# A change to a kernel

A Trainium2 kernel in raw Bass. Each change is traced through the code before it is run; then its result is given, and at the end why.

## The inputs

From the reference program:

~~~python
D_MODEL = 1024
BATCH = 1
SEQ = 128
DEPTH = 2
DEC_BATCH = 1
DEC_SEQ = 512
PAST_LEN = 128
GRID_W = 64
N_BRANCH = 4
BR_W = 256
MLA_H = 4
MLA_NOPE = 64
MLA_ROPE = 32
MLA_V = 64
MLA_Q_LORA = 256
MLA_KV_LORA = 128
GDN_H = 4
GDN_DK = 64
GDN_DV = 64
GDN_CHUNK = 64
SHORT_K = 3
HY_W = 256
HY_BANDS = 16
HY_EMB = 1 + 2 * HY_BANDS
HY_FH = 64
HY_SLOW_DECAY = math.log(1e-2) / 1.5
HY_FAST_DECAY = math.log(1e-2) / 0.3
DA_H = 4
DA_DK = 32
DA_DV = 64
D_FF = 4 * D_MODEL
ROPE_BASE = 10000.0
Q_BLOCK = 128
EPS = 1e-6
IN_SPLITS = (MLA_Q_LORA, MLA_KV_LORA, MLA_ROPE,
             GDN_H * GDN_DK, GDN_H * GDN_DK, GDN_H * GDN_DV, GDN_H * GDN_DV, 2 * GDN_H, 2 * GDN_H,
             3 * HY_W,
             DA_H * 2 * DA_DK, DA_H * 2 * DA_DK, DA_H * DA_DV,
             N_BRANCH * D_MODEL)
kernel_name = 'hybrid_diffusion_prefix_trunk'
~~~

The reference program's inputs, by name, type and shape:

~~~text
x_prompt: float32 [1, 128, 1024]
x_sample: float32 [1, 512, 1024]
cache_mla_ckv: float32 [1, 2, 128, 128]
cache_mla_kpe: float32 [1, 2, 128, 32]
cache_diff_k: float32 [1, 2, 128, 4, 2, 32]
cache_diff_v: float32 [1, 2, 128, 4, 64]
state_gdn: float32 [1, 2, 2, 4, 64, 64]
c: float32 [1, 1024]
c_ctx: float32 [1024]
w_ada: float32 [2, 1024, 6144]
b_ada: float32 [2, 6144]
norm_mix_w: float32 [2, 1024]
norm_mlp_w: float32 [2, 1024]
w_in: float32 [2, 1024, 7088]
mla_q_norm_w: float32 [2, 256]
mla_w_uq: float32 [2, 256, 384]
mla_kv_norm_w: float32 [2, 128]
mla_w_ukv: float32 [2, 128, 512]
gdn_conv_w: float32 [2, 3, 768]
gdn_a_log: float32 [2, 2, 4]
gdn_dt_bias: float32 [2, 2, 4]
gdn_norm_w: float32 [2, 64]
hy_conv_w: float32 [2, 3, 768]
hy_conv_b: float32 [2, 768]
hy_f_w1: float32 [2, 33, 64]
hy_f_b1: float32 [2, 64]
hy_f_w2: float32 [2, 64, 64]
hy_f_b2: float32 [2, 64]
hy_f_w3: float32 [2, 64, 512]
hy_f_freq: float32 [2, 64]
hy_d: float32 [2, 256]
da_lq1: float32 [2, 32]
da_lk1: float32 [2, 32]
da_lq2: float32 [2, 32]
da_lk2: float32 [2, 32]
da_norm_w: float32 [2, 64]
w_branch: float32 [2, 4, 256, 1024]
w_out: float32 [2, 1024, 1024]
mlp_w1: float32 [2, 1024, 4096]
mlp_w2: float32 [2, 4096, 1024]
final_norm_w: float32 [1024]
~~~

## The kernel

This version passes the check below. Parts that the changes do not touch are left out, as marked.

~~~python
import math
from contextlib import ExitStack
import numpy as np
import concourse.bass as bass
from concourse import mybir
F32 = mybir.dt.float32
F32R = mybir.dt.float32r
ALU = mybir.AluOpType
ACT = mybir.ActivationFunctionType
AX = mybir.AxisListType
P = 128
D = 1024
KC = D // P
DEPTH = 2
LAT, CTX = 512, 128
T = LAT + CTX
NT = T // P
SEGS = ((0, LAT), (LAT, T))
HALF = T // 2
# ... lines 20 to 24 left out
RING = 4
N_EARLY, N_LATE = 16, 32
N_ADA = N_EARLY + N_LATE
N_WIN, N_GATE, N_OUT = 24, 32, 8
GROUPS = 4
N_GROUP = 2 * KC + N_EARLY // GROUPS
# ... lines 31 to 36 left out
B_MLP = B_OUT + N_OUT
N_BLOCKS = B_MLP + GROUPS * N_GROUP
PER_SLOT = N_BLOCKS // RING
def mlp_at(q):
    return B_MLP + q + (q + 2) // 4
# ... lines 42 to 44 left out
W_GATE, W_OUT, W_MLP = N_WIN, N_WIN + N_GATE, N_WIN + N_GATE + N_OUT
CV = LAT + CTX + 2
PAD = CV + 2
# ... lines 48 to 67 left out
QUART = LAT // 2
DFT, DFT_W = layout([("ce", 2 * 2 * QUART), ("co", 2 * 2 * QUART), ("ci", 2 * 2 * QUART), ("csp", 2 * CTX), ("win", NT * 512), ("z", T)])
# ... lines 70 to 76 stand in the diff
        self.sem, self.per_layer, self.base, self.unit = sem, per_layer, base, unit
    def nth(self, l, n):
        return self.sem, (l * self.per_layer + (self.base + n)) * self.unit
class Chain:
    def __init__(self, eng, sem, per_layer):
        self.eng, self.sem, self.per_layer, self.n, self.l = eng, sem, per_layer, 0, 0
    def link(self, ins):
        ins.then_inc(self.sem, 1)
        self.n += 1
        self.eng.wait_ge(self.sem, self.l * self.per_layer + self.n)
def trunk(nc, ins, outs, links):
    ctx = ExitStack()
    with ctx:
        def sb(name, shape):
            return ctx.enter_context(nc.sbuf_tensor(name, shape, F32))
        def signal(name, per_layer, base=0, unit=1):
            return Signal(ctx.enter_context(nc.semaphore(name)), per_layer, base, unit)
        def sbr(name, shape):
            return ctx.enter_context(nc.sbuf_tensor(name, shape, F32R))
        h_high = sbr("h_high", [P, KC, T])
        stage = sb("stage", [P, 2, PAD])
        mod = sb("mod", [P, 48, 2])
        mod_a = sb("mod_a", [P, 2, KC, 2])
        rows_kept = sb("rows_kept", [P, 2, P])
        ab_raw = rows_kept.rearrange("p c n -> p (c n)")[:, 0:NT * 16]
        gt_half = sb("gt_half", [P, KC, 2])
        cond = sb("cond_s", [P, KC, 2])
# ... lines 104 to 109 stand in the diff
        w_proj = sbr("w_proj_high", [P, 2, P])
        x_kept = nc.dram_tensor("x_kept", [P, KC, T], F32, kind="Internal").ap()
        ARENA = 22016
        with ExitStack() as mixer:
            h = mixer.enter_context(nc.sbuf_tensor("h_norm", [P, KC, T], F32))
            arena = mixer.enter_context(nc.sbuf_tensor("arena", [P, ARENA], F32))
            ring = mixer.enter_context(nc.sbuf_tensor("w_ring", [P, RING, 10, P], F32))
            par = mixer.enter_context(nc.sbuf_tensor("par", [P, PAR_W], F32))
            con = mixer.enter_context(nc.sbuf_tensor("con", [P, CON_W], F32))
            bout = mixer.enter_context(nc.sbuf_tensor("bout", [P, 4, 2, T], F32))
        FLOW = ARENA - 3 * KC * T - 4 * KC * P
        h_low = sbr("h_low", [P, KC, T])
        z_high = sbr("z_high", [P, KC, T])
        z_low = sbr("z_low", [P, KC, T])
        flow = sb("flow", [P, FLOW])
        w_high = sbr("w_high", [P, 2, KC, P])
        w_low = sbr("w_low", [P, 2, KC, P])
        x = sb("x_res", [P, KC, T])
        W_END = ARENA - KC * T
        ring_low = sbr("w_ring_low", [P, RING, 10, P])
# ... lines 130 to 135 stand in the diff
            a, w = PAR[name]
            return par[rows, a:a + w]
        def c_(name, rows=slice(0, P)):
            a, w = CON[name]
            return con[rows, a:a + w]
# ... lines 141 to 157 left out
        dft = cv(DFT_W)
# ... lines 159 to 172 left out
        def table(name):
            a, w = DFT[name]
            return dft[:, a:a + w]
        ce, co, ci = (table(n).rearrange("p (k c f) -> p k c f", k=2, c=2) for n in ("ce", "co", "ci"))
# ... lines 177 to 182 stand in the diff
        hspec = dft[:, at_win:at_win + 2048].rearrange("p (f s c n) -> p f s c n", f=2, s=2, c=2)
# ... lines 184 to 251 left out
        hid_sq = tg
# ... lines 253 to 257 left out
        ring_in = [signal(f"ring_in{j}", PER_SLOT, N_EARLY // RING, 16) for j in range(RING)]
# ... lines 259 to 264 stand in the diff
        mod_ready = signal("mod_ready", 2)
        residual = signal("residual_added", 40, 1)
        x_squared = signal("x_squared", 16)
# ... lines 268 to 276 stand in the diff
        filt_arg = signal("filt_arg", 2)
# ... lines 278 to 380 left out
        gate_act = signal("gate_act", N_GATE)
# ... lines 382 to 393 stand in the diff
        hid_ready = signal("hid_ready", 32)
# ... lines 395 to 398 left out
# ... lines 399 to 404 stand in the diff
            return psA[:, 0:2, :] if f == 0 else psD[:, 1].rearrange("p (b n) -> p b n", b=2)
# ... lines 406 to 434 left out
        def late_at(b, i):
            return psD[:, b, 960 + 2 * i:962 + 2 * i]
        def dense_banks(b):
# ... lines 438 to 443 stand in the diff
        block = ctx.enter_context(nc.Block())
        @block.sync
        def _(sp):
            sp.dma_start(cond[:], ins["cond"]).then_inc(cond_in.sem, 16)
            sp.dma_start(con[:, 0:CON_FIRST], ins["const"][:, 0:CON_FIRST]).then_inc(const_in.sem, 16)
# ... lines 449 to 479 left out
        def _(pool):
# ... lines 481 to 487 left out
            def low_part(l, n, slot, more=0):
                pool.wait_ge(w_high_in.sem, l * N_SPLIT + more + (n + 1))
                g.tensor_tensor(w_low[:, n % 2], ring[:, slot, 0:KC, :], w_high[:, n % 2].bitcast(F32),
                                ALU.subtract).then_inc(w_low_in.sem, 1)
            def projection_low(l, i):
                pool.wait_ge(*proj_high_in.nth(l, i + 1))
                at = 2 * i % RING
# ... lines 495 to 506 stand in the diff
# ... lines 507 to 646 left out
        def _(pe):
            mm = nc.tensor.matmul
            def split_part(out, par_, k, w_, x_, first=False, final=False):
                for s in range(2):
                    last = mm(out[:, s, 0:HALF], w_[:, par_, k, :], x_[:, k, s * HALF:(s + 1) * HALF], start=first,
                              stop=final)
                return last
# ... lines 654 to 670 left out
            def landed(l, place, turns=0):
                j = place % RING
                pe.wait_ge(ring_in[j].sem, (l * PER_SLOT + turns + ((N_EARLY + place) // RING + 1)) * 16)
# ... lines 674 to 682 left out
            def first_norm_sum():
                for c in range(KC):
                    pe.wait_ge(*x_squared.nth(0, c + 1))
                    for a, b in SEGS:
# ... lines 687 to 730 stand in the diff
                pe.nop().then_inc(block_done.sem, 1)
            def gate_input_rows(l):
                for part, src in enumerate((h_high, h_low)):
# ... lines 734 to 744 left out
            def hyena(l):
                flat = psA[0:64, 2:4, :].rearrange("p b n -> p (b n)")
                def windowed(tiles):
                    for t in tiles:
                        if t in (2, 3):
# ... lines 750 to 756 stand in the diff
                for a, b in SEGS:
# ... lines 758 to 1353 left out
            def mlp_group(l, g, start=False):
                def early(j):
                    landed(l, early_at(j), g * (N_GROUP // RING))
                    rows_of(psA[:, 1, 0:P], early_at(j) % RING, j, PACK).then_inc(block_done.sem, 1)
                def turn_early(j):
                    if j == PACK - 1:
                        turn_rows(l, psA[:, 0, bass.ds(g * (2 * PACK), 2 * PACK)], N_LATE, PACK, g)
# ... lines 1361 to 1369 stand in the diff
                    else:
                        pe.wait_ge(hid_relu.sem, l * 32 + g * 8 + (j - 1))
                    dense_split(dense_banks(j % 2), j % 2, h_high, h_low, (w_low_in.sem, weights_at(j)))
                    if j % 4 == 1:
                        early(j // 4)
                    if j % 4 == 2:
                        turn_early(j // 4)
                for m in range(KC):
                    pe.wait_ge(w_high_in.sem, weights_at(KC + m))
                    if m < 2:
                        pe.wait_ge(hid_relu.sem, l * 32 + g * 8 + (7 + m))
                    else:
                        pe.wait_ge(residual.sem, l * 40 + g * 8 + (1 + 8 + m - 1))
                    dense_split(dense_banks(m % 2), m % 2, z_high, z_low, (w_low_in.sem, weights_at(KC + m)),
                                (lambda k: (hid_ready.sem, l * 32 + g * 8 + (k + 1))) if m == 0 else None)
                    if m % 4 == 1:
                        early(2 + m // 4)
                    if m % 4 == 2:
                        turn_early(2 + m // 4)
# ... lines 1389 to 1403 left out
            for l in range(DEPTH):
# ... lines 1405 to 1410 left out
                mla(l)
# ... lines 1412 to 1422 stand in the diff
            chain = Chain(act, act_chain.sem, links[1])
            def evac(l, n, dst):
                act.wait_ge(*block_done.nth(l, n + 1))
                a(halves(dst), dense_banks(n % 2)[:, :, 0:HALF], ACT.Copy).then_inc(dense_out.sem, 1)
            def evac_apart(l, n, lat, ctx_):
                act.wait_ge(*block_done.nth(l, n + 1))
                src = dense_banks(n % 2)
                a(lat[:, 0:HALF], src[:, 0, 0:HALF], ACT.Copy)
                a(lat[:, HALF:LAT], src[:, 1, 0:LAT - HALF], ACT.Copy)
                a(ctx_, src[:, 1, LAT - HALF:HALF], ACT.Copy).then_inc(dense_out.sem, 1)
            def win_high(l, n):
                high_part(l, n, n)
# ... lines 1435 to 1442 stand in the diff
                act.wait_ge(ring_in[j].sem, (l * PER_SLOT + turns + ((N_EARLY + place) // RING + 1)) * 16)
                act.wait_ge(block_done.sem, l * N_BLOCKS + turns * RING + (RING + N_EARLY + place - back + 1))
                a(w_high[:, n % 2], ring[:, j, 0:KC, :], ACT.Copy).then_inc(w_high_in.sem, 1)
# ... lines 1446 to 1481 stand in the diff
# ... lines 1482 to 1512 left out
                def square(c):
                    act.wait_ge(*g_silu.nth(l, c + 1))
                    a(rn[:, c], qkv[:, c], ACT.Square).then_inc(qk_sq.sem, 1)
# ... lines 1516 to 1745 left out
            def mlp_high(l, q, g):
                high_part(l, mlp_at(q), W_MLP + q, g * (N_GROUP // RING), 2 if q < 2 else mlp_at(q) - mlp_at(q - 2))
            def mlp_group(l, g, made, at_end=False):
                for q in range(made, 1):
                    mlp_high(l, q, g)
# ... lines 1751 to 1772 stand in the diff
            act.wait_ge(cond_in.sem, 16)
            a(cond_t[:], cond[:], ACT.Tanh, scale=0.5).then_inc(cond_tanh.sem, 1)
# ... lines 1775 to 1786 stand in the diff
# ... lines 1787 to 1789 left out
# ... lines 1790 to 1803 stand in the diff
            v = nc.vector
            chain = Chain(dve, dve_chain.sem, links[0])
            link = chain.link
            def norm_scale(which, name):
                return v.scalar_tensor_tensor(out=mod_a[:, which], in0=mod[:, which * 24 + 8:which * 24 + 16],
# ... lines 1809 to 1836 stand in the diff
                i = n % 6
                if bias is None:
                    link(v.tensor_scalar(dst, st[:, 1:1 + CV], w[:, 3 * i + 1:3 * i + 2], None, ALU.mult))
# ... lines 1840 to 1857 left out
            def hyena(l):
                w, bias = p_("hcw"), p_("hcb")
                r = slice(0, 64)
                flat = psA[0:64, 2:4, :].rearrange("p b n -> p (b n)")[:, 0:T]
                def windowed(tiles):
                    for t in tiles:
# ... lines 1864 to 1866 left out
# ... lines 1867 to 1873 stand in the diff
                        sin_arg(l, 2, flat, p_("hb2", r), r)
# ... lines 1875 to 1880 stand in the diff
# ... lines 1881 to 2309 left out
            def mla(l):
# ... lines 2311 to 2331 left out
                for n in range(4):
                    dve.wait_ge(*d_rot_ps.nth(l, n + 1))
                    dst = (d_q if n < 2 else d_k)[:, n % 2, 0:LAT]
# ... lines 2335 to 2337 left out
                for n in range(5):
                    dve.wait_ge(*rot_ps.nth(l, n + 1))
                    dst = m_q[64:96, n - 1, 0:LAT] if n else kpe[64:96, 0:LAT]
# ... lines 2341 to 2353 left out
            def merge(l):
                for i in range(N_FLOW, N_GATE):
# ... lines 2356 to 2360 left out
                    v.scalar_tensor_tensor(out=halves(mt), in0=halves(tg[:, b]), scalar=1.0, in1=ps, op0=ALU.add, op1=ALU.mult)\
                        .then_inc(proj_used.sem, 1)
                    dve.wait_ge(*proj_used.nth(l, i + 1))
# ... lines 2364 to 2371 stand in the diff
                TAIL = (N_GATE - N_FLOW) // 2
# ... lines 2373 to 2380 left out
                norm_scale(1, "nmlp").then_inc(mod_ready.sem, 1)
                dve.wait_ge(*mod_ready.nth(l, 2))
            def sum_squares(l, c, at_end):
                n = at_end * (KC - 2) + c
# ... lines 2385 to 2391 stand in the diff
                        sum_squares(l, m - 1, 0)
# ... lines 2393 to 2398 stand in the diff
                mlp_group(l, GROUPS - 1, True)
            def mlp_group(l, g, at_end):
                def keep_early(j):
                    dve.wait_ge(block_done.sem,
                                l * N_BLOCKS + g * N_GROUP + (RING + N_EARLY + early_at(j) + 1))
                    keep_rows(psA[:, 1, 0:P], N_LATE)
                for j in range(KC):
                    dve.wait_ge(hid_square.sem, l * 32 + g * 8 + (j + 1))
                    v.tensor_copy(z_high[:, j], hid_sq[:, j % 2]).then_inc(hid_high.sem, 1)
                    dve.wait_ge(hid_high.sem, l * 32 + g * 8 + (j + 1))
                    v.tensor_tensor(z_low[:, j], hid_sq[:, j % 2], z_high[:, j].bitcast(F32), ALU.subtract)\
                        .then_inc(hid_ready.sem, 1)
# ... lines 2411 to 2421 stand in the diff
            v.scalar_tensor_tensor(out=cond_t[:], in0=cond_t[:], scalar=1.0, in1=cond[:], op0=ALU.add, op1=ALU.mult)\
                .then_inc(first_rows_in.sem, 1)
            dve.wait_ge(first_rows_in.sem, 1)
            v.tensor_scalar(cond_pad[:, :, 2 * PACK - 2:2 * PACK], cond_t[:], 0.5, None, ALU.mult).then_inc(residual.sem, 1)
            for i in range(N_EARLY // RING):
                dve.wait_ge(block_done.sem, RING + (i + 1) * RING)
                v.tensor_copy(first_rows[:, i * P:(i + 1) * P], psA[:, i, 0:P]).then_inc(first_rows_in.sem, 1)
# ... lines 2429 to 2439 stand in the diff
                dve.wait_ge(*turned_ps.nth(l, 0))
                link(v.tensor_tensor(mod[:, 0:16], psA[:, 0, 0:32].rearrange("p (m s) -> p m s", s=2),
# ... lines 2442 to 2448 stand in the diff
                mla(l)
# ... lines 2450 to 2459 stand in the diff
        "w_mlp": (DEPTH, GROUPS * 2 * KC, P, KC * P), "par": (DEPTH, P, PAR_W), "dft": (P, DFT_W)}
# ... lines 2461 to 2464 left out
    def put(dst, table, name, value, rows=slice(0, P)):
# ... lines 2466 to 2497 left out
    dft = np.zeros((P, DFT_W), np.float32)
    f = np.arange(QUART)
    halves = {}
    for name, n in (("ce", np.arange(0, LAT, 2)), ("co", np.arange(1, LAT, 2))):
        a = 2 * np.pi * ((n[:, None] * f[None]) % (2 * LAT)) / (2 * LAT)
        halves[name] = np.stack([np.cos(a), np.sin(a)], 1)
# ... lines 2504 to 2529 left out
    con, dft = constants()
# ... lines 2531 to 2596 left out
def build(nc):
    ins = {k: nc.dram_tensor(f"in_{k}", s, F32, kind="ExternalInput").ap() for k, s in SPEC.items()}
    outs = {k: nc.dram_tensor(f"out_{k}", s, F32, kind="ExternalOutput").ap() for k, s in OUTS.items()}
# ... lines 2600 to 2609 left out
    st = r["out_state"].reshape(DEPTH, 2, 64, 2, 2, 64).transpose(0, 3, 4, 1, 2, 5)
# ... lines 2611 to 2614 left out
~~~

## The check

Each version is built for the chip and then run in the instruction-level simulator with its race detector on. The run must end, and the outputs must be finite and agree with the reference within bounds. A version can fail by a data race, a semaphore race, a deadlock, NaN or inf, wrong values, a read of memory that it has not written, or a refusal by the build. The simulator fills memory that was never written with NaN and refuses most reads of bytes that still belong to an earlier tile.

## Change 1, to the kernel above

~~~diff
--- before.py
+++ after.py
@@ -70,7 +70,7 @@
 TWO_PI_HI = 6.28125
 TWO_PI_LO = 2 * math.pi - TWO_PI_HI
 ROUND = 12582912.0
-DVE_LINKS = 227
+DVE_LINKS = 235
 ACT_LINKS = 7
 class Signal:
     def __init__(self, sem, per_layer, base=0, unit=1):
@@ -104,6 +104,7 @@
         cond_pad = sb("cond_pad", [P, KC, 32 + 2 * (PACK - 1)])
         cond_t = sb("cond_t", [P, KC, 2])
         rs = sb("rs", [P, T])
+        shift_s = sb("shift_of_two_blocks", [P, 2, 2])
         lam_s = sb("lam_s", [P, 72])
         att_s = sb("att_s", [P, 240])
         q_pad_odd = sb("q_pad_odd", [P, 4, P])
@@ -130,6 +131,7 @@
         par_high = sbr("par_reused", [P, PAR_W])
         con_high = sbr("con_reused", [P, CON_W])
         bout_low = sbr("bout_low", [P, 4, 2, T])
+        sqs = bout.rearrange("p b c t -> p (b c) t")
         psD = ctx.enter_context(nc.psum_tensor("ps_dense", [P, 2, 1024], F32))
         psA = ctx.enter_context(nc.psum_tensor("ps_aux", [P, 4, 512], F32))
         def p_(name, rows=slice(0, P)):
@@ -177,6 +179,8 @@
         dcsp = table("csp").rearrange("p (c f) -> p c f", c=2)
         win = table("win").rearrange("p (t c) -> p t c", t=NT)
         zf = table("z")[0:33]
+        at_z = DFT["z"][0]
+        assert at_z + DFT["z"][1] == DFT_W
         at_win = DFT["win"][0]
         v_odd = flat_filt[:, 0:1024].rearrange("p (f c n) -> p f c n", f=2, c=2)
         vspec = flat_filt[:, 1024:2048].rearrange("p (s c n) -> p s c n", s=2, c=2)
@@ -259,6 +263,7 @@
         block_done = signal("block_done", N_BLOCKS, RING + N_EARLY)
         params_in = signal("params_and_tables_in", 2, 0, 16)
         dft_in = signal("dft_in", 1, 0, 16)
+        z_in = signal("filter_positions_in", 1, 0, 16)
         first_rows_in = signal("condition_and_first_rows_in", 0)
         rows_in = signal("modulation_rows_in", N_TURN)
         turned_ps = signal("modulation_turned_ps", N_TURN, N_EARLY // PACK)
@@ -268,9 +273,9 @@
         squares_in = signal("squares_summed", 2 * (KC - 2))
         sumsq_done = signal("sumsq_done", 2)
         rstd_ready = signal("rstd_ready", 2)
-        x_scaled = signal("x_scaled", 16)
-        h_ready = signal("h_ready", 16)
-        h_last = signal("context_columns_shifted", 16)
+        x_scaled = signal("x_and_unscaled_blocks_scaled", KC + 2)
+        h_shifted = signal("first_h_shifted", 0)
+        y_used = signal("unscaled_steps_done", 2 * KC)
         dense_out = signal("dense_out", N_WIN)
         conv_out = signal("conv_out", 12)
         filt_ps = signal("filt_ps", 2 + NT)
@@ -382,12 +387,11 @@
         proj_used = signal("proj_used", N_GATE)
         x_out = signal("x_kept_out", 1, 0, 16)
         x_back = signal("x_back", KC, 0, 16)
-        merged_high = signal("merged_high", KC)
         merged_ready = signal("merged_ready", KC)
         w_high_in = signal("w_high_ready", N_SPLIT)
         w_low_in = signal("w_low_ready", N_SPLIT)
-        h_high_in = signal("h_high_ready", 2 * KC)
-        h_split = signal("h_split", 2 * KC)
+        h_high_in = signal("unscaled_and_h_high_ready", 2 * KC)
+        h_low_in = signal("unscaled_and_h_low_ready", 2 * KC)
         hid_relu = signal("hid_relu", 32)
         hid_square = signal("hid_square", 32)
         hid_high = signal("hid_high", 32)
@@ -399,6 +403,20 @@
         dve_chain = signal("dve_chain", 0)
         act_chain = signal("act_chain", 0)
         held_waits = signal("held_waits", 0)
+        def norm_of(l, which):
+            return 2 * l + which
+        def y_high_of(l, which, c):
+            return h_high_in.nth(norm_of(l, which), c + 1)
+        def y_low_of(l, which, c):
+            return h_low_in.nth(norm_of(l, which), c + 1)
+        def h_high_of(l, which, c):
+            return h_high_in.nth(norm_of(l, which), KC + c + 1)
+        def h_low_of(l, which, c):
+            return h_low_in.nth(norm_of(l, which), KC + c + 1)
+        def y_step(l, which, n):
+            return y_used.nth(norm_of(l, which) - 1, n)
+        def block_scaled(l, which, b):
+            return x_scaled.nth(norm_of(l, which), KC + b + 1)
         def halves(ap):
             return ap.rearrange("p (s n) -> p s n", s=2)
         def spectrum(f):
@@ -438,6 +456,12 @@
             return psD[:, b, :].rearrange("p (s n) -> p s n", s=2)
         def aux_banks(b):
             return psA[:, 2 * b:2 * b + 2, :]
+        def sum_bank(l, which):
+            if l == 0 and which == 0:
+                return psD[:, 0, :]
+            b = 0 if which else 2
+            return psA[:, b:b + 2, :].rearrange("p b n -> p (b n)")
+        shift_bank = psA[:, 1, 400:404]
         def held(eng, *event):
             eng.wait_ge(*event)
             eng.nop().then_inc(held_waits.sem, 1)
@@ -495,12 +519,17 @@
                 g.tensor_tensor(ring_low[:, at, KC:KC + 2, :], ring[:, at, KC:KC + 2, :], w_proj[:].bitcast(F32), ALU.subtract)\
                     .then_inc(proj_low_in.sem, 1)
             for l in range(DEPTH):
+                if l:
+                    for n in range(2):
+                        low_part(l, n, n)
                 held(pool, *residual.nth(l, 0))
                 held(pool, *block_done.nth(l, 0))
-                pool.dma_start(dft, ins["dft"]).then_inc(dft_in.sem, 16)
-                for n in range(2):
-                    low_part(l, n, n)
-                held(pool, *x_scaled.nth(l, KC))
+                pool.dma_start(zf, ins["dft"][0:33, at_z:DFT_W]).then_inc(z_in.sem, 16)
+                pool.dma_start(dft[:, 0:at_z], ins["dft"][:, 0:at_z]).then_inc(dft_in.sem, 16)
+                if l == 0:
+                    for n in range(2):
+                        low_part(l, n, n)
+                held(pool, *x_scaled.nth(norm_of(l, 0), KC))
                 pool.dma_start(x_kept, x[:]).then_inc(x_out.sem, 16)
                 for n in range(2, 8):
                     low_part(l, n, n % RING)
@@ -687,44 +716,104 @@
                         last = mm(psD[:, 0, a:b], c_("ones"), h[:, c, a:b], start=c == 0, stop=c == KC - 1)
                 last.then_inc(sumsq_done.sem, 1)
             def norm_sum(l, at_end):
+                out = sum_bank(l + at_end, 1 - at_end)
                 pe.wait_ge(*squares_in.nth(l, (1 + at_end) * (KC - 2)))
                 for a, b in SEGS:
-                    mm(psD[:, 0, a:b], c_("ones"), h[:, KC - 2, a:b], start=True, stop=False)
+                    mm(out[:, a:b], c_("ones"), sqs[:, KC - 2, a:b], start=True, stop=False)
                 pe.wait_ge(*x_squared.nth(l, (2 + at_end) * KC))
                 for a, b in SEGS:
-                    last = mm(psD[:, 0, a:b], c_("ones"), h[:, KC - 1, a:b], start=False, stop=True)
+                    last = mm(out[:, a:b], c_("ones"), sqs[:, KC - 1, a:b], start=False, stop=True)
                 last.then_inc(sumsq_done.sem, 1)
             def filter_first(l):
                 pe.wait_ge(const_rest_in.sem, 32)
                 pe.wait_ge(*params_in.nth(l, 1))
-                pe.wait_ge(*dft_in.nth(l, 1))
+                pe.wait_ge(*z_in.nth(l, 1))
                 out = psA[0:64, 2:4, :].rearrange("p b n -> p (b n)")
                 for a, b in SEGS:
                     last = mm(out[:, a:b], p_("w1", slice(0, 33)), zf[:, a:b], start=True, stop=True)
                 last.then_inc(filt_ps.sem, 1)
-            def first_blocks(l, which):
-                n = W_MLP if which else 0
+            def first_blocks():
                 for kk in range(0, KC, 2):
                     for b in range(2):
                         if kk == 0:
-                            if which:
-                                pe.wait_ge(*residual.nth(l, 7 + b))
-                            pe.wait_ge(*w_low_in.nth(l, n + b + 1))
+                            pe.wait_ge(*w_low_in.nth(0, b + 1))
                         for k in (kk, kk + 1):
                             if b == 0:
-                                pe.wait_ge(*h_high_in.nth(l, which * KC + k + 1))
+                                pe.wait_ge(*h_high_of(0, 0, k))
                             split_part(dense_banks(b), b, k, w_high, h_high, k == 0)
                             split_part(dense_banks(b), b, k, w_low, h_high)
                 for b in range(2):
                     for k in range(KC):
                         if b == 0:
-                            pe.wait_ge(*h_split.nth(l, which * KC + k + 1))
-                        if which == 0 and b == 0 and k == 0:
-                            filter_first(l)
+                            pe.wait_ge(*h_low_of(0, 0, k))
+                        if b == 0 and k == 0:
+                            filter_first(0)
                         last = split_part(dense_banks(b), b, k, w_high, h_low, False, k == KC - 1)
                     last.then_inc(block_done.sem, 1)
+            def unscaled_blocks(l, which):
+                n = W_MLP if which else 0
+                pe.wait_ge(*mod_ready.nth(l, 1 + which))
+                if which:
+                    pe.wait_ge(*residual.nth(l, KC - 1))
+                for b in range(2):
+                    place = mlp_at(b) if which else b
+                    landed(l, place)
+                    for k in range(KC):
+                        last = mm(shift_bank[:, 2 * b:2 * b + 2], ring[:, place % RING, k, :],
+                                  mod[:, which * 24 + k, 0:2], start=k == 0, stop=k == KC - 1)
+                last.then_inc(y_used.sem, 1)
+                def rest_of_second(k):
+                    if k == 0:
+                        pe.wait_ge(*w_low_in.nth(l, n + 2))
+                    split_part(dense_banks(1), 1, k, w_low, h_high).then_inc(y_used.sem, 1)
+                for k in range(KC):
+                    if k == 2:
+                        if which:
+                            pe.wait_ge(*y_low_of(l, which, KC - 2))
+                        norm_sum(l if which else l - 1, 1 - which)
+                    pe.wait_ge(*y_high_of(l, which, k))
+                    for b in range(2):
+                        if k == 0:
+                            pe.wait_ge(*w_high_in.nth(l, n + b + 1))
+                            if not which:
+                                pe.wait_ge(*residual.nth(l - 1, 39 + b))
+                        split_part(dense_banks(b), b, k, w_high, h_high, k == 0)
+                        if b == 0:
+                            if k == 0:
+                                pe.wait_ge(*w_low_in.nth(l, n + 1))
+                            split_part(dense_banks(b), b, k, w_low, h_high)
+                    if k:
+                        rest_of_second(k - 1)
+                rest_of_second(KC - 1)
+                for b in range(2):
+                    for k in range(KC):
+                        if b == 0:
+                            pe.wait_ge(*y_low_of(l, which, k))
+                        last = split_part(dense_banks(b), b, k, w_high, h_low, False, k == KC - 1)
+                        if b == 1 and k < KC - 1:
+                            last.then_inc(y_used.sem, 1)
+                    last.then_inc(block_done.sem, 1)
+                    if b == 0 and not which:
+                        pe.wait_ge(*rstd_ready.nth(l, 1))
+                        filter_first(l)
+            def next_block(l, which, low_ready):
+                out = dense_banks(0)
+                pe.wait_ge(*block_scaled(l, which, 0))
+                for k in range(KC):
+                    pe.wait_ge(*h_high_of(l, which, k))
+                    split_part(out, 0, k, w_high, h_high, k == 0)
+                pe.wait_ge(*low_ready)
+                for k in range(KC):
+                    split_part(out, 0, k, w_low, h_high)
+                for k in range(KC):
+                    pe.wait_ge(*h_low_of(l, which, k))
+                    last = split_part(out, 0, k, w_high, h_low, False, k == KC - 1)
+                last.then_inc(block_done.sem, 1)
             def win_block(l, n):
                 pe.wait_ge(*w_high_in.nth(l, n + 1))
+                if n == 2 and l:
+                    next_block(l, 0, w_low_in.nth(l, n + 1))
+                    return
                 pe.wait_ge(*dense_out.nth(l, n - 1))
                 dense_split(dense_banks(n % 2), n % 2, h_high, h_low, w_low_in.nth(l, n + 1))
             for _ in range(RING):
@@ -750,7 +839,10 @@
                             pe.wait_ge(*filt_out.nth(l, t - 1))
                         mm(psA[:, t % 2 if t < 4 else 2, :], ssin[0:64, t * P:(t + 1) * P], p_("w3", slice(0, 64)), start=True,
                            stop=True).then_inc(filt_ps.sem, 1)
-                first_blocks(l, 0)
+                if l:
+                    unscaled_blocks(l, 0)
+                else:
+                    first_blocks()
                 held(pe, *mod_ready.nth(l, 1))
                 win_block(l, 2)
                 held(pe, *filt_sin.nth(l, 1))
@@ -1361,9 +1453,12 @@
                 def weights_at(j):
                     return l * N_SPLIT + g * (2 * KC) + (W_MLP + j + 1)
                 if start:
-                    first_blocks(l, 1)
+                    unscaled_blocks(l, 1)
                     early(0)
-                for j in range(2 if start else 0, KC):
+                    pe.wait_ge(w_high_in.sem, weights_at(2))
+                    next_block(l, 1, (w_low_in.sem, weights_at(2)))
+                    turn_early(0)
+                for j in range(3 if start else 0, KC):
                     pe.wait_ge(w_high_in.sem, weights_at(j))
                     if j < 2:
                         pe.wait_ge(residual.sem, l * 40 + g * 8 + (1 + 7 + j))
@@ -1412,11 +1507,9 @@
                 attention(l)
                 merge(l)
                 out_proj(l)
-                pe.wait_ge(*mod_ready.nth(l, 2))
-                norm_sum(l, 0)
                 mlp(l)
-                pe.wait_ge(*residual.nth(l, 39))
-                norm_sum(l, 1)
+            pe.wait_ge(*residual.nth(DEPTH - 1, 39))
+            norm_sum(DEPTH - 1, 1)
         @block.scalar
         def _(act):
             a = nc.scalar.activation
@@ -1435,8 +1528,14 @@
             def evac_conv(l, n):
                 if n >= 2:
                     act.wait_ge(*conv_out.nth(l, n - 1))
-                evac_apart(l, n, stage[:, n % 2, 1:1 + LAT], stage[:, n % 2, 3 + LAT:3 + T])
-                if n + 2 < 14:
+                lat, ctx_ = stage[:, n % 2, 1:1 + LAT], stage[:, n % 2, 3 + LAT:3 + T]
+                if l and n < 2:
+                    act.wait_ge(*block_scaled(l, 0, n))
+                    a(lat, lat, ACT.Identity, bias=shift_s[:, n, 0:1])
+                    a(ctx_, ctx_, ACT.Identity, bias=shift_s[:, n, 1:2]).then_inc(dense_out.sem, 1)
+                else:
+                    evac_apart(l, n, lat, ctx_)
+                if n + 2 < 14 and not (l and n == 0):
                     win_high(l, n + 2)
             def high_part(l, place, n, turns=0, back=2):
                 j = place % RING
@@ -1446,36 +1545,48 @@
             def projection_high(l, i):
                 act.wait_ge(*block_done.nth(l, B_GATE + 2 * i))
                 a(w_proj[:], ring[:, 2 * i % RING, KC:KC + 2, :], ACT.Copy).then_inc(proj_high_in.sem, 1)
-            def square(l, c, n):
+            def square(l, c, n, dst=sqs):
                 act.wait_ge(*residual.nth(l, n))
-                a(h[:, c], x[:, c], ACT.Square).then_inc(x_squared.sem, 1)
+                a(dst[:, c], x[:, c], ACT.Square).then_inc(x_squared.sem, 1)
             def squares(l):
+                act.wait_ge(*mod_ready.nth(l, 2))
                 for c in range(KC):
                     if c + 2 < N_OUT:
                         high_part(l, B_OUT + c + 2, W_OUT + c + 2)
+                    if c == KC - 2:
+                        mlp_high(l, 0, 0)
                     if c == KC - 1:
-                        mlp_high(l, 0, 0)
                         nc.scalar.preload_act_table(ACT.Ln)
+                        mlp_high(l, 1, 0)
                     square(l, c, c + 1)
+                    unscaled_high(1, c)
+            def unscaled_high(which, c):
+                for s, (p, q) in enumerate(SEGS):
+                    last = a(h_high[:, c, p:q], x[:, c, p:q], ACT.Identity, scale=mod_a[:, which, c, s:s + 1])
+                last.then_inc(h_high_in.sem, 1)
             def root(l, which):
                 act.wait_ge(*sumsq_done.nth(l, which + 1))
-                chain.link(a(rs[:], psD[:, 0, 0:T], ACT.Ln, scale=1.0 / D, bias=c_("eps")))
+                chain.link(a(rs[:], sum_bank(l, which)[:, 0:T], ACT.Ln, scale=1.0 / D, bias=c_("eps")))
                 a(rs[:], rs[:], ACT.Exp, scale=-0.5).then_inc(rstd_ready.sem, 1)
-                if which:
-                    mlp_high(l, 1, 0)
-            def modulate(l, which):
-                act.wait_ge(*mod_ready.nth(l, 1 + which))
+            def modulate():
                 for c in range(KC):
-                    act.wait_ge(*x_scaled.nth(l, which * KC + c + 1))
-                    a(h[:, c, 0:LAT], h[:, c, 0:LAT], ACT.Identity, scale=mod_a[:, which, c, 0:1],
-                      bias=mod[:, which * 24 + c, 0:1]).then_inc(h_ready.sem, 1)
-                    high_of_h(l, which * KC + c, c)
-                    if which == 0 and c == 0:
-                        win_high(l, 1)
-            def high_of_h(l, n, c):
-                act.wait_ge(*h_ready.nth(l, n + 1))
-                act.wait_ge(*h_last.nth(l, n + 1))
-                a(h_high[:, c], h[:, c], ACT.Copy).then_inc(h_high_in.sem, 1)
+                    act.wait_ge(*h_shifted.nth(0, c + 1))
+                    a(h_high[:, c], h[:, c], ACT.Copy).then_inc(h_high_in.sem, 1 if c else KC + 1)
+                    if c == 0:
+                        win_high(0, 1)
+            def shifted(l, which):
+                for c in range(KC):
+                    act.wait_ge(*x_scaled.nth(norm_of(l, which), c + 1))
+                    act.wait_ge(*y_step(l, which, 1 + c + 1))
+                    for s, (p, q) in enumerate(SEGS):
+                        last = a(h_high[:, c, p:q], sqs[:, c, p:q], ACT.Identity,
+                                 bias=mod[:, which * 24 + c, s:s + 1])
+                    last.then_inc(h_high_in.sem, 1)
+                    if c == 5:
+                        if which:
+                            mlp_high(l, 2, 0)
+                        else:
+                            win_high(l, 2)
             def hyena(l):
                 def sine(n):
                     act.wait_ge(*filt_arg.nth(l, n))
@@ -1751,22 +1862,39 @@
                 for j in range(KC):
                     if j + 1 >= made:
                         mlp_high(l, j + 1, g)
-                    act.wait_ge(block_done.sem, l * N_BLOCKS + g * N_GROUP + (RING + N_EARLY + mlp_at(j) + 1))
-                    if j >= 2:
-                        act.wait_ge(hid_ready.sem, l * 32 + g * 8 + (j - 1))
-                    a(halves(hid_sq[:, j % 2]), dense_banks(j % 2)[:, :, 0:HALF], ACT.Relu).then_inc(hid_relu.sem, 1)
+                    if made and j < 2:
+                        act.wait_ge(*block_scaled(l, 1, j))
+                        for s, (p, q) in enumerate(SEGS):
+                            last = a(hid_sq[:, j, p:q], hid_sq[:, j, p:q], ACT.Relu, bias=shift_s[:, j, s:s + 1])
+                        last.then_inc(hid_relu.sem, 1)
+                    else:
+                        act.wait_ge(block_done.sem, l * N_BLOCKS + g * N_GROUP + (RING + N_EARLY + mlp_at(j) + 1))
+                        if j >= 2:
+                            act.wait_ge(hid_ready.sem, l * 32 + g * 8 + (j - 1))
+                        a(halves(hid_sq[:, j % 2]), dense_banks(j % 2)[:, :, 0:HALF], ACT.Relu).then_inc(hid_relu.sem, 1)
                     act.wait_ge(hid_relu.sem, l * 32 + g * 8 + (j + 1))
                     a(hid_sq[:, j % 2], hid_sq[:, j % 2], ACT.Square).then_inc(hid_square.sem, 1)
                 for m in range(1, KC):
                     mlp_high(l, KC + m, g)
                     if at_end and m >= 2:
                         square(l, m - 2, 8 + g * 8 + m - 1)
-                if at_end:
+                if at_end and l + 1 < DEPTH:
+                    win_high(l + 1, 0)
+                    square(l, KC - 2, 8 + g * 8 + KC - 1)
+                    nc.scalar.preload_act_table(ACT.Ln)
+                    act.wait_ge(*mod_ready.nth(l + 1, 1))
+                    for c in range(5):
+                        unscaled_high(0, c)
+                    win_high(l + 1, 1)
+                    square(l, KC - 1, 8 + g * 8 + KC)
+                    for c in range(5, KC):
+                        unscaled_high(0, c)
+                elif at_end:
                     nc.scalar.preload_act_table(ACT.Ln)
                     for m in (KC - 2, KC - 1):
                         square(l, m, 8 + g * 8 + m + 1)
             def mlp(l):
-                mlp_group(l, 0, 2)
+                mlp_group(l, 0, 3)
                 with act.Fori(0, GROUPS - 2) as g:
                     mlp_group(l, g + 1, 0)
                 mlp_group(l, GROUPS - 1, 0, True)
@@ -1775,12 +1903,15 @@
             act.wait_ge(x_in.sem, 16)
             act.wait_ge(const_in.sem, 16)
             for c in range(KC):
-                square(0, c, 0)
+                square(0, c, 0, h)
             for l in range(DEPTH):
                 chain.l, chain.n = l, 0
                 root(l, 0)
-                win_high(l, 0)
-                modulate(l, 0)
+                if l:
+                    shifted(l, 0)
+                else:
+                    win_high(l, 0)
+                    modulate()
                 act.wait_ge(const_rest_in.sem, 32)
                 hyena(l)
                 gdn(l)
@@ -1790,14 +1921,14 @@
                 high_part(l, B_OUT + 1, W_OUT + 1, 0, 3)
                 squares(l)
                 root(l, 1)
-                modulate(l, 1)
+                shifted(l, 1)
                 mlp(l)
                 n_links = chain.n
             assert n_links == links[1], ("ACT_LINKS", n_links)
             chain.l, chain.n = DEPTH, 0
             root(DEPTH, 0)
             for c in range(KC):
-                act.wait_ge(*x_scaled.nth(DEPTH, c + 1))
+                act.wait_ge(*x_scaled.nth(norm_of(DEPTH, 0), c + 1))
                 a(h[:, c], h[:, c], ACT.Identity, scale=c_("fin")[:, c:c + 1]).then_inc(y_ready.sem, 1)
         @block.vector
         def _(dve):
@@ -1809,28 +1940,70 @@
                                               scalar=1.0, in1=p_(name).unsqueeze(2).to_broadcast([P, KC, 2]),
                                               op0=ALU.add, op1=ALU.mult)
             def norm(l, which):
-                ahead = l == 0 and which == 0
-                if not ahead:
+                if l == DEPTH:
                     dve.wait_ge(*rstd_ready.nth(l, which + 1))
                 if l == DEPTH:
                     scale_all()
                     return
-                for c in range(KC + 1):
-                    if c < KC and not ahead:
-                        v.tensor_tensor(h[:, c], x[:, c], rs[:], ALU.mult).then_inc(x_scaled.sem, 1)
-                    if c:
-                        dve.wait_ge(*x_scaled.nth(l, which * KC + c))
-                        v.tensor_scalar(h[:, c - 1, LAT:T], h[:, c - 1, LAT:T], mod_a[:, which, c - 1, 1:2],
-                                        mod[:, which * 24 + c - 1, 1:2], ALU.mult, ALU.add).then_inc(h_last.sem, 1)
+                def first_shift(c):
+                    dve.wait_ge(*x_scaled.nth(0, c + 1))
+                    for s, (p, q) in enumerate(SEGS):
+                        last = v.tensor_scalar(h[:, c, p:q], h[:, c, p:q], mod_a[:, 0, c, s:s + 1], mod[:, c, s:s + 1],
+                                               ALU.mult, ALU.add)
+                    last.then_inc(h_shifted.sem, 1)
+                first_shift(0)
                 for c in range(KC):
-                    low_of_h(l, which * KC + c, c)
-            def scale_all():
+                    if c + 1 < KC:
+                        first_shift(c + 1)
+                    dve.wait_ge(*h_high_of(0, 0, c))
+                    v.tensor_tensor(h_low[:, c], h[:, c], h_high[:, c].bitcast(F32), ALU.subtract)                        .then_inc(h_low_in.sem, 1 if c else KC + 1)
+            def unscaled_low(l, which, c):
+                dve.wait_ge(*y_high_of(l, which, c))
+                for s, (p, q) in enumerate(SEGS):
+                    last = v.scalar_tensor_tensor(out=h_low[:, c, p:q], in0=x[:, c, p:q], scalar=mod_a[:, which, c, s:s + 1],
+                                                  in1=h_high[:, c, p:q].bitcast(F32), op0=ALU.mult, op1=ALU.subtract)
+                last.then_inc(h_low_in.sem, 1)
+            def keep_shift(l, which):
+                dve.wait_ge(*y_step(l, which, 1))
+                v.tensor_copy(shift_s.rearrange("p b s -> p (b s)"), shift_bank)
+            def scaled_norm(l, which):
+                def shifted_low(c):
+                    dve.wait_ge(*h_high_of(l, which, c))
+                    if c < KC - 1:
+                        dve.wait_ge(*y_step(l, which, 1 + KC + c + 1))
+                    else:
+                        dve.wait_ge(*block_done.nth(l, (mlp_at(1) if which else 1) + 1))
+                    for s, (p, q) in enumerate(SEGS):
+                        last = v.scalar_tensor_tensor(out=h_low[:, c, p:q], in0=sqs[:, c, p:q],
+                                                      scalar=mod[:, which * 24 + c, s:s + 1],
+                                                      in1=h_high[:, c, p:q].bitcast(F32), op0=ALU.add, op1=ALU.subtract)
+                    last.then_inc(h_low_in.sem, 1)
+                def scale_block(b):
+                    dve.wait_ge(*block_done.nth(l, (mlp_at(b) if which else b) + 1))
+                    src = dense_banks(b)
+                    if which:
+                        last = v.tensor_tensor(halves(hid_sq[:, b]), src[:, :, 0:HALF], halves(rs[:]), ALU.mult)
+                    else:
+                        st = stage[:, b]
+                        v.tensor_tensor(st[:, 1:1 + HALF], src[:, 0, 0:HALF], rs[:, 0:HALF], ALU.mult)
+                        v.tensor_tensor(st[:, 1 + HALF:1 + LAT], src[:, 1, 0:LAT - HALF], rs[:, HALF:LAT], ALU.mult)
+                        last = v.tensor_tensor(st[:, 3 + LAT:3 + T], src[:, 1, LAT - HALF:HALF], rs[:, LAT:T], ALU.mult)
+                    last.then_inc(x_scaled.sem, 1)
+                dve.wait_ge(*rstd_ready.nth(l, which + 1))
                 for c in range(KC):
-                    v.tensor_tensor(h[:, c], x[:, c], rs[:], ALU.mult).then_inc(x_scaled.sem, 1)
-            def low_of_h(l, n, c):
-                dve.wait_ge(*h_high_in.nth(l, n + 1))
-                v.tensor_tensor(h_low[:, c], h[:, c], h_high[:, c].bitcast(F32), ALU.subtract)\
-                    .then_inc(h_split.sem, 1)
+                    for s, (p, q) in enumerate(SEGS):
+                        last = v.scalar_tensor_tensor(out=sqs[:, c, p:q], in0=x[:, c, p:q], scalar=mod_a[:, which, c, s:s + 1],
+                                                      in1=rs[:, p:q], op0=ALU.mult, op1=ALU.mult)
+                    last.then_inc(x_scaled.sem, 1)
+                scale_block(0)
+                shifted_low(0)
+                shifted_low(1)
+                scale_block(1)
+                for c in range(2, KC):
+                    shifted_low(c)
+            def scale_all(more=0):
+                for c in range(KC):
+                    v.tensor_tensor(h[:, c], x[:, c], rs[:], ALU.mult).then_inc(x_scaled.sem, 1 if c + 1 < KC else 1 + more)
             def conv(l, n, dst, w, bias):
                 dve.wait_ge(*dense_out.nth(l, n + 1))
                 st = stage[:, n % 2]
@@ -1867,7 +2040,6 @@
                         f, b = hprod[:, at:at + 256], hprod[:, at + 256:at + 512]
                         v.tensor_tensor(filt[:, t, 0], f, b, ALU.add)
                         v.tensor_tensor(filt[:, t, 1], b, f, ALU.subtract).then_inc(filt_out.sem, 1)
-                dve.wait_ge(*dft_in.nth(l, 1))
                 sin_arg(l, 1, flat, p_("hb1", r), r)
                 for n, dst in enumerate((hx0[:, 0], hx0[:, 1], hx1[:, 0], hx1[:, 1], hv[:, 0], hv[:, 1])):
                     if n == 2:
@@ -1875,6 +2047,7 @@
                     conv(l, n, dst, w, bias)
                     if n == 3:
                         dve.wait_ge(*x_out.nth(l, 1))
+                        dve.wait_ge(*dft_in.nth(l, 1))
                     if n in (3, 4):
                         windowed(((0, 1), (2, 3, 4))[n - 3])
                 dve.wait_ge(*ab_rows_ps.nth(l, 1))
@@ -2364,8 +2537,7 @@
                     link(v.tensor_tensor(x[:, d], x[:, d], mt, ALU.add))
                     if i < N_GATE - KC:
                         continue
-                    v.tensor_copy(z_high[:, d], x[:, d]).then_inc(merged_high.sem, 1)
-                    dve.wait_ge(*merged_high.nth(l, d + 1))
+                    link(v.tensor_copy(z_high[:, d], x[:, d]))
                     v.tensor_tensor(z_low[:, d], x[:, d], z_high[:, d].bitcast(F32), ALU.subtract)\
                         .then_inc(merged_ready.sem, 1)
                 dve.wait_ge(*turned_ps.nth(l, N_LATE))
@@ -2385,7 +2557,7 @@
                 dve.wait_ge(*x_squared.nth(l, (1 + at_end) * KC + c + 1))
                 if c > 1:
                     dve.wait_ge(*squares_in.nth(l, n - 1))
-                v.tensor_tensor(h[:, c], h[:, c], h[:, c - 1], ALU.add).then_inc(squares_in.sem, 1)
+                v.tensor_tensor(sqs[:, c], sqs[:, c], sqs[:, c - 1], ALU.add).then_inc(squares_in.sem, 1)
             def out_proj(l):
                 for m in range(KC):
                     if m >= 2:
@@ -2393,6 +2565,11 @@
                     dve.wait_ge(*block_done.nth(l, B_OUT + m + 1))
                     dve.wait_ge(*x_back.nth(l, m + 1))
                     add_residual(x[:, m], aux_banks(m % 2), gt_half[:, m]).then_inc(residual.sem, 1)
+                    if m == KC - 1:
+                        keep_shift(l, 1)
+                    if m:
+                        unscaled_low(l, 1, m - 1)
+                unscaled_low(l, 1, KC - 1)
             def mlp(l):
                 with dve.Fori(0, GROUPS - 1) as g:
                     mlp_group(l, g, False)
@@ -2411,11 +2588,20 @@
                 for m in range(KC):
                     if at_end and m >= 2:
                         sum_squares(l, m - 1, 1)
+                    if at_end and m == KC - 1 and l + 1 < DEPTH:
+                        for c in range(2):
+                            unscaled_low(l + 1, 0, c)
                     dve.wait_ge(block_done.sem, l * N_BLOCKS + g * N_GROUP + (RING + N_EARLY + mlp_at(KC + m) + 1))
                     dve.wait_ge(residual.sem, l * 40 + g * 8 + (1 + m + 1))
                     add_residual(x[:, m], dense_banks(m % 2), mod[:, 40 + m]).then_inc(residual.sem, 1)
                     if m == 5:
                         keep_early(PACK - 1)
+                    if at_end and m == KC - 2 and l + 1 < DEPTH:
+                        begin(l + 1)
+                if at_end and l + 1 < DEPTH:
+                    keep_shift(l + 1, 0)
+                    for c in range(2, KC):
+                        unscaled_low(l + 1, 0, c)
             v.memset(cond_pad[:], 0.0)
             v.memset(stage[:], 0.0)
             dve.wait_ge(cond_tanh.sem, 1)
@@ -2429,11 +2615,11 @@
                 if i == 2:
                     dve.wait_ge(x_in.sem, 16)
                     dve.wait_ge(*rstd_ready.nth(0, 1))
-                    scale_all()
+                    scale_all(2)
             dve.wait_ge(x_in.sem, 16)
-            for l in range(DEPTH):
+            def begin(l):
+                assert l == 0 or chain.n == links[0], ("DVE_LINKS", chain.n)
                 chain.l, chain.n = l, 0
-                dve.wait_ge(*residual.nth(l, 0))
                 dve.wait_ge(*params_in.nth(l, 1))
                 v.memset(stage[:, :, 0:1], 0.0)
                 link(v.memset(stage[:, :, 1 + LAT:3 + LAT], 0.0))
@@ -2442,7 +2628,13 @@
                                      p_("bada")[:, 0:16].unsqueeze(2).to_broadcast([P, 16, 2]), ALU.add))
                 norm_scale(0, "nmix").then_inc(mod_ready.sem, 1)
                 dve.wait_ge(*mod_ready.nth(l, 1))
-                norm(l, 0)
+            for l in range(DEPTH):
+                if l == 0:
+                    dve.wait_ge(*residual.nth(0, 0))
+                    begin(0)
+                    norm(0, 0)
+                else:
+                    scaled_norm(l, 0)
                 dve.wait_ge(const_rest_in.sem, 32)
                 hyena(l)
                 gdn(l)
@@ -2450,10 +2642,9 @@
                 attention(l)
                 merge(l)
                 out_proj(l)
-                norm(l, 1)
+                scaled_norm(l, 1)
                 mlp(l)
-                n_links = chain.n
-            assert n_links == links[0], ("DVE_LINKS", n_links)
+            assert chain.n == links[0], ("DVE_LINKS", chain.n)
             norm(DEPTH, 0)
 SPEC = {"const": (P, CON_W), "x": (P, KC, T), "cond": (P, KC, 2), "w_early": (DEPTH, N_EARLY, P, KC * P), "w_late": (DEPTH, N_LATE, P, KC * P),
         "w_in": (DEPTH, N_WIN, P, KC * P), "w_gate": (DEPTH, N_GATE, P, 10 * P), "w_out": (DEPTH, N_OUT, P, KC * P),
~~~

### Trace

**Step 1. Hunks in order.**
- DVE_LINKS goes from 227 to 235.
- `shift_s` is a new SBUF tensor, 16 bytes per partition.
- `sqs` is a view [P,8,T] of `bout`.
- `zf` gets its own DMA and its semaphore `z_in`.
- `x_scaled` now counts 10 per norm, `h_high_in`/`h_low_in` 16 per norm, `y_used` 16 per norm. `h_ready`, `h_last`, `h_split`, `merged_high` go.
- `sum_bank` moves the sum of squares out of psD[:,0]: which=1 to psA banks 0–1, which=0 (l≥1) to banks 2–3. `shift_bank` is psA bank 1, columns 400–403.
- Pool runs `low_part` 0 and 1 earlier for l=1.
- PE: `unscaled_blocks`, `next_block`, and an altered start of `mlp_group`.
- ACT: unscaled high parts, `shifted`, bias from `shift_s`.
- DVE: `begin`, `unscaled_low`, `keep_shift`, `scaled_norm`.

**Step 2. Link count.** `link(v.tensor_copy(z_high[:, d], x[:, d]))` replaces a counted signal for the last KC merge steps: 8 more links, and 227+8=235. `begin(l+1)` asserts the old count, then resets it. The printed lines after it in `mlp_group` are `add_residual`, `unscaled_low` and `keep_shift`, none of which is printed with a link. The constant agrees.

**Step 3. Counts of the first norm.** `modulate` increments `h_high_in` by 9, then by 1 seven times: 16. `h_high_of(0,0,0)` waits for 9 and c=7 waits for 16. `h_low_in` is the same. `scale_all(2)` gives 7+3=10 on `x_scaled`, and norm 1 starts from 10. An engine increment of 9 or 3 is unusual: the Trainium skill's overview says compute semaphores increment by 1. Whether that is a refusal or only a habit is not settled by any printed line, so a small risk of H remains.

**Step 4. Counts of `y_used`.** Shift step 1, `rest_of_second` k=0..7 gives 8, block 1 low parts k=0..6 give 7: 16. `y_step(l, which, 1 + c + 1)` means `rest_of_second(c)` completed, which follows every unscaled read of h_high[c]; ACT may then overwrite it. `y_step(…, 1 + KC + c + 1)` means block 1 has read h_low[c], and block 0 read it before; c=7 uses `block_done` of block 1. These overwrites are ordered.

**Step 5. Layer end, does it cycle?** At m=6 DVE adds residual 39, then `begin(1)` waits for the parameters and `turned_ps`, and increments `mod_ready`. ACT: `win_high(1,0)` needs q=62 done, `square` 6 needs residual 39, then `mod_ready`, then `unscaled_high` 0–4. DVE at m=7: `sum_squares(6)`, two `unscaled_low`, then the q=63 block and residual 40. ACT then `win_high(1,1)`, `square` 7, columns 5–7. No circle among these. The `params_in` issuer is in left-out Pool lines, and whether it waits for residual 40 cannot be read.

**Step 6. Dense banks at the next layer.** `residual.nth(l - 1, 39 + b)`: b=0 is m=6 added (psD[:,0]), b=1 is m=7 added (psD[:,1]). Both are free before `start=k == 0`. The two open groups lie in different banks, so neither clears the other's has_written bits.

**Step 7. Shift bank.** For which=1, PE waits `residual.nth(l, KC - 1)`, that is m=0..6 added. m=6 reads aux_banks(0), psA 0–1, and m=7 reads banks 2–3, so bank 1 is free. The two shift groups run one after the other; the second `start` clears bits of a finished group. `keep_shift` reads bank 1 before `unscaled_low(l, 1, 6)` on DVE's FIFO, and `norm_sum` comes after `y_low_of(l, which, KC - 2)`. That write into bank 1 is ordered after the read. For which=0 the sum goes to banks 2–3 and does not meet it.

**Step 8. Who may write the sum's banks after the sum?** ACT's `root` reads `sum_bank(l, which)[:, 0:T]`. For which=0, banks 2–3 are next written by `filter_first`, and `pe.wait_ge(*rstd_ready.nth(l, 1))` stands before it in `unscaled_blocks`, guarded by `not which`. What stands there for which=1? T=640: the read covers all of bank 0 and psA[:,1,0:128].

**Step 9. The next PE writer for which=1.** `mlp_group(..., start=True)` runs `unscaled_blocks(l, 1)`, then `early(0)`: `landed(...)`, then `rows_of(psA[:, 1, 0:P], ...)`. That is bank 1, columns 0–127, exactly the second segment of the sum. Does any wait between `norm_sum` (k=2) and `early(0)` imply that the Ln has read it?
- `y_high_of(l, 1, k)`, k to 7: incremented by `unscaled_high(1, c)` in `squares`, which ACT runs before `root(l, 1)`.
- `y_low_of`: DVE's `unscaled_low` in `out_proj`, before `scaled_norm` waits `rstd_ready`.
- `w_high_in` for W_MLP+1, +2, already waited for at k=0, before the sum: `mlp_high(l, 0, 0)` and `mlp_high(l, 1, 0)`, both inside `squares`, before the root. `w_low_in`, also waited for before the sum, follows them on Pool.
- `landed`: the ring's DMA for place B_MLP+2; a ring slot depends on the earlier block, and nothing printed links it to the root.

None is later than the root. The first waits that imply it, `weights_at(2)` (`mlp_high(l, 2, 0)` inside `shifted`) and `block_scaled(l, 1, 0)` in `next_block`, come after `early(0)`.

**Step 10. Did removed code hold it?** Before, the sum was in psD[:,0], and `first_blocks(l, 1)` waited on `h_high_in` from `modulate`, after the root. Both protections are gone. `rows_of`'s body is left out; its arguments are output, slot, j and PACK. It may hold a wait, but nothing printed shows one on `rstd_ready`. In time the Ln probably reads first, since block work separates them, but no semaphore makes it so. The Trainium skill's PSUM page has no arbitration between TensorE and ScalarE on one bank and quadrant, and asks for a semaphore guard by bank.

**Step 11. Remaining places.** `next_block` waits `block_scaled(…, 0)` before reusing psD[:,0]. `scale_block` has one PSUM input, legal for VectorE. ACT reads `shift_s` only after `block_scaled`, later on DVE than `keep_shift`. With made=3, ACT makes q=0,1 in `squares`, 2 in `shifted`, 3 at j=2: none is missed. `sqs` is written after the merge has consumed `bout` (`mod_ready.nth(l, 2)`). `dft_in` is waited before the windowed tiles, `z_in` before `zf`. No other fault closes on printed lines.

**Step 12. Forecast.** The firmest finding is an unordered pair: ACT's Ln read of psA[:,1,0:128] and PE's `early(0)` write there, first met in layer 0's MLP start. The increment of 9 and the unseen parameter DMA are only possibilities. A data race is expected.

Verdict before the run: it fails with a data race (chance of passing: 30 in 100).

### Result

The version failed with a data race.

~~~text
PsumBankConflict: PSUM bank conflict (core 0): PE WRITE(ps_aux) and the earlier Activation READ(ps_aux) both use PSUM bank 5, partitions 0-31, and nothing orders them: the earlier instruction is Activation instruction #442 and engine PE is only synchronized with Activation instructions through #441.
Prior Instruction I-24521 : ACT Activation wait:S[sumsq_done]>=2 out=[dt.float32@rs_set:[[640, 128], [1, 640]]] in=[dt.float32@ps_aux_set:[[2048, 128], [1, 640]], dt.float32@con_set:[[3496, 128], [1, 1]], 0.0009765625, 0] func=ActivationFunctionType.Ln  update:S[act_chain]++1
Current Instruction I-9520 :  PE Matmult wait:S[ring_in2]>=464 out=[dt.float32@ps_aux_set+512:[[2048, 32], [1, 128]]] in=[dt.float32@w_ring_set+2560:[[5120, 128], [1, 128]], dt.float32@cond_pad_set+6:[[304, 128], [1, 32]]] start_tensor_calc=True stop_tensor_calc=False tile_size=(128, 32) tile_position=(0, 0) 
~~~

## Trying a fix

Step 9 found this. The message's Ln, waiting for sumsq_done>=2, reads ps_aux columns 0 to 639; the matmul behind ring_in2>=464 writes ps_aux+512, which is `early(0)`. A repair can order that write after the Ln; `filter_first` already has such a wait.

~~~diff
--- before.py
+++ after.py
@@ -1455,4 +1455,5 @@
                 if start:
                     unscaled_blocks(l, 1)
+                    pe.wait_ge(*rstd_ready.nth(l, 2))
                     early(0)
                     pe.wait_ge(w_high_in.sem, weights_at(2))
~~~

`rstd_ready` rises on the Exp, which follows the Ln through `chain.link`, so the wait orders the read before the write. The root needs only `norm_sum`, issued earlier on PE, so no cycle arises on printed lines. The next rise of `rstd_ready` needs a later sum on PE, so the count is safe. No semaphore or link count changes. A fault hidden behind this one, in left-out ring or parameter code, is the main risk. Chance of passing: 77 in 100.

The patched version passed the check.

The run confirms that the race is gone and that no further fault stops the simulated program; the patched version was not run on a chip. The patch cures the fault: `early(0)` now starts after the Exp, a little later than the Ln read that it must follow. It gives up only the overlap of `early(0)` with that root. The printed lines show no other place to mend, and the change stays whole.

## Why change 1 failed

The deciding rule is the one on the Trainium skill's PSUM page: accesses by two engines to one bank and quadrant must be ordered by semaphore, whatever the address. Before the change the sum lay in psD[:,0], and `first_blocks(l, 1)` waited for `modulate`, which follows the root.

On a chip, an overlap would raise `PSUM_COLLISION` and spoil the read. The remaining matmuls likely separate the two in time, but nothing guarantees it (not run).

The trace in hindsight. Steps 8 to 10 decided it: the read extent of 640 columns, the list of waits before `early(0)`, and the two lost protections.

Step 2's list of the lines after `begin(l + 1)` omits `sum_squares` at m=7, which holds no link either, so its count stands. Recounted: 227+8=235; 9+7=16; 7+3=10; 1+8+7=16; residual 39 and 40; 640-512=128; q=62 for `win_high(1,0)`.

Step 3's doubt about increments of 9 and 3 is settled for the build and simulator: the patched version keeps them and passes. Step 5's doubt about the `params_in` issuer rested on left-out Pool lines; the pass shows no deadlock. Step 10 left `rows_of`'s body open; the message shows that nothing in it ordered the write after the Ln.

To carry over. When a PSUM result moves to another bank, list the next access to that bank and quadrant by each other engine. Check that a wait at or before that access in its engine's program is signalled by the last reader or by work ordered after it, not by work that the reading engine did before the read.
